# Final phase of the trunk: order of the last output-projection units, placement of the final-norm statistic, and the scaling and storing of the output

A Trainium2 kernel in raw Bass, reviewed for correctness before it was run.

## The reference

~~~python
import math
import jax, jax.numpy as jnp
from jax import lax
import numpy as np
D_MODEL = 2048
BATCH = 1
SEQ = 256
DEPTH = 2
CHUNK = 64
Q_BLOCK = 128
N_MIXERS = 2
MLA_HEADS = 16
Q_LORA = 512
KV_LORA = 512
NOPE_DIM = 128
ROPE_DIM = 64
V_DIM = 128
ROPE_THETA = 10000.0
SB_HEADS = 16
SB_HEAD_DIM = D_MODEL // SB_HEADS
N_MEM = 256
MEM_HEADS = 4
MEM_HEAD_DIM = 128
D_FF = 5632
CONV_W = 3
EPS = 1e-6
N_A = (DEPTH + 1) // 2
N_B = DEPTH // 2
kernel_name = "hybrid_mla_stickbreaking_convffn_trunk"
def _rmsnorm(x, g):
    xf = x.astype(jnp.float32)
    y = xf * lax.rsqrt(jnp.mean(xf * xf, axis=-1, keepdims=True) + EPS)
    return (y * g.astype(jnp.float32)).astype(x.dtype)
def _rope_tables(positions, dtype):
    inv_freq = ROPE_THETA ** (-jnp.arange(0, ROPE_DIM, 2, dtype=jnp.float32) / ROPE_DIM)
    ang = positions.astype(jnp.float32)[..., None] * inv_freq
    ang = jnp.concatenate([ang, ang], axis=-1)
    return jnp.cos(ang).astype(dtype), jnp.sin(ang).astype(dtype)
def _apply_rope(x, cos, sin):
    half = ROPE_DIM // 2
    rot = jnp.concatenate([-x[..., half:], x[..., :half]], axis=-1)
    return x * cos + rot * sin
def _sweep_query_blocks(block_fn, qs):
    b, h, s, _ = qs[0].shape
    nb = s // Q_BLOCK
    qb = tuple(q.reshape(b, h, nb, Q_BLOCK, q.shape[-1]).transpose(2, 0, 1, 3, 4) for q in qs)
    starts = jnp.arange(nb, dtype=jnp.int32) * Q_BLOCK
    out = lax.map(lambda a: block_fn(*a), (*qb, starts))
    return out.transpose(1, 2, 0, 3, 4).reshape(b, h, s, out.shape[-1])
def _mla(h, cos, sin, w_down, q_norm, w_uq, kv_norm, w_ukv, w_o):
    b, s, _ = h.shape
    down = h @ w_down
    c_q = _rmsnorm(down[..., :Q_LORA], q_norm)
    c_kv = _rmsnorm(down[..., Q_LORA:Q_LORA + KV_LORA], kv_norm)
    k_rope = _apply_rope(down[..., Q_LORA + KV_LORA:], cos, sin)
    q = (c_q @ w_uq).reshape(b, s, MLA_HEADS, NOPE_DIM + ROPE_DIM)
    q_nope = q[..., :NOPE_DIM].transpose(0, 2, 1, 3)
    q_rope = _apply_rope(q[..., NOPE_DIM:], cos[:, :, None], sin[:, :, None]).transpose(0, 2, 1, 3)
    kv = (c_kv @ w_ukv).reshape(b, s, MLA_HEADS, NOPE_DIM + V_DIM)
    k_nope = kv[..., :NOPE_DIM].transpose(0, 2, 1, 3)
    v = kv[..., NOPE_DIM:].transpose(0, 2, 1, 3)
    scale = 1.0 / math.sqrt(NOPE_DIM + ROPE_DIM)
    k_chunk = jnp.arange(s, dtype=jnp.int32) // CHUNK
    def block(qn, qr, start):
        sc = (jnp.einsum('bhqd,bhkd->bhqk', qn, k_nope)
              + jnp.einsum('bhqd,bkd->bhqk', qr, k_rope)).astype(jnp.float32) * scale
        q_chunk = (start + jnp.arange(Q_BLOCK, dtype=jnp.int32)) // CHUNK
        allowed = k_chunk[None, :] <= q_chunk[:, None]
        p = jax.nn.softmax(jnp.where(allowed, sc, -jnp.inf), axis=-1).astype(v.dtype)
        return jnp.einsum('bhqk,bhkd->bhqd', p, v)
    o = _sweep_query_blocks(block, (q_nope, q_rope))
    return o.transpose(0, 2, 1, 3).reshape(b, s, MLA_HEADS * V_DIM) @ w_o
def _stick_breaking(h, w_qkv, w_o):
    b, s, _ = h.shape
    qkv = (h @ w_qkv).reshape(b, s, 3, SB_HEADS, SB_HEAD_DIM).transpose(2, 0, 3, 1, 4)
    q, k, v = qkv[0], qkv[1], qkv[2]
    scale = 1.0 / math.sqrt(SB_HEAD_DIM)
    k_idx = jnp.arange(s, dtype=jnp.int32)
    def block(qb, start):
        z = jnp.einsum('bhqd,bhkd->bhqk', qb, k).astype(jnp.float32) * scale
        t_idx = start + jnp.arange(Q_BLOCK, dtype=jnp.int32)
        strict = k_idx[None, :] < t_idx[:, None]
        log_keep = jnp.where(strict, jax.nn.log_sigmoid(-z), 0.0)
        later = lax.cumsum(log_keep, axis=3, reverse=True) - log_keep
        a = jnp.where(strict, jnp.exp(jax.nn.log_sigmoid(z) + later), 0.0).astype(v.dtype)
        return jnp.einsum('bhqk,bhkd->bhqd', a, v)
    o = _sweep_query_blocks(block, (q,))
    return o.transpose(0, 2, 1, 3).reshape(b, s, SB_HEADS * SB_HEAD_DIM) @ w_o
def _mem_cross_attn(h, hm, w_q, w_kv, w_o):
    b, s, _ = h.shape
    q = (h @ w_q).reshape(b, s, MEM_HEADS, MEM_HEAD_DIM)
    kv = (hm @ w_kv).reshape(b, hm.shape[1], 2, MEM_HEADS, MEM_HEAD_DIM)
    sc = jnp.einsum('bqhd,bkhd->bhqk', q, kv[:, :, 0]).astype(jnp.float32) / math.sqrt(MEM_HEAD_DIM)
    p = jax.nn.softmax(sc, axis=-1).astype(h.dtype)
    o = jnp.einsum('bhqk,bkhd->bqhd', p, kv[:, :, 1])
    return o.reshape(b, s, MEM_HEADS * MEM_HEAD_DIM) @ w_o
def _conv_ffn(h, w_in, conv_w, conv_b, w_out):
    s = h.shape[1]
    u = h @ w_in
    pad = jnp.pad(u, ((0, 0), (CONV_W - 1, 0), (0, 0)))
    u = conv_b + sum(conv_w[j] * pad[:, j:j + s] for j in range(CONV_W))
    gate, up = u[..., :D_FF], u[..., D_FF:]
    return (jax.nn.silu(gate) * up) @ w_out
def setup_inputs(seed: int = 0) -> dict:
    key = jax.random.key(seed)
    ks = jax.random.split(key, 24)
    f32 = jnp.float32
    def w(k, shape, fan_in):
        return jax.random.normal(k, shape, f32) * (fan_in ** -0.5)
    def gain(k, shape):
        return 1.0 + 0.01 * jax.random.normal(k, shape, f32)
    D = D_MODEL
    return {
        "x": jax.random.normal(ks[0], (BATCH, SEQ, D), f32),
        "mem": jax.random.normal(ks[1], (BATCH, N_MEM, D), f32),
        "positions": jnp.broadcast_to(jnp.arange(SEQ, dtype=jnp.int32), (BATCH, SEQ)),
        "norm_mix": gain(ks[2], (DEPTH, D)),
        "norm_mem_q": gain(ks[3], (DEPTH, D)),
        "norm_mem_kv": gain(ks[4], (DEPTH, D)),
        "norm_ffn": gain(ks[5], (DEPTH, D)),
        "norm_final": gain(ks[6], (D,)),
        "mla_w_down": w(ks[7], (N_A, D, Q_LORA + KV_LORA + ROPE_DIM), D),
        "mla_q_norm": gain(ks[8], (N_A, Q_LORA)),
        "mla_w_uq": w(ks[9], (N_A, Q_LORA, MLA_HEADS * (NOPE_DIM + ROPE_DIM)), Q_LORA),
        "mla_kv_norm": gain(ks[10], (N_A, KV_LORA)),
        "mla_w_ukv": w(ks[11], (N_A, KV_LORA, MLA_HEADS * (NOPE_DIM + V_DIM)), KV_LORA),
        "mla_w_o": w(ks[12], (N_A, MLA_HEADS * V_DIM, D), MLA_HEADS * V_DIM),
        "sb_w_qkv": w(ks[13], (N_B, D, 3 * SB_HEADS * SB_HEAD_DIM), D),
        "sb_w_o": w(ks[14], (N_B, SB_HEADS * SB_HEAD_DIM, D), SB_HEADS * SB_HEAD_DIM),
        "mem_w_q": w(ks[15], (DEPTH, D, MEM_HEADS * MEM_HEAD_DIM), D),
        "mem_w_kv": w(ks[16], (DEPTH, D, 2 * MEM_HEADS * MEM_HEAD_DIM), D),
        "mem_w_o": w(ks[17], (DEPTH, MEM_HEADS * MEM_HEAD_DIM, D), MEM_HEADS * MEM_HEAD_DIM),
        "ffn_w_in": w(ks[18], (DEPTH, D, 2 * D_FF), D),
        "ffn_conv_w": w(ks[19], (DEPTH, CONV_W, 2 * D_FF), CONV_W),
        "ffn_conv_b": 0.02 * jax.random.normal(ks[20], (DEPTH, 2 * D_FF), f32),
        "ffn_w_out": w(ks[21], (DEPTH, D_FF, D), D_FF),
    }
def reference(x, mem, positions, norm_mix, norm_mem_q, norm_mem_kv, norm_ffn, norm_final,
              mla_w_down, mla_q_norm, mla_w_uq, mla_kv_norm, mla_w_ukv, mla_w_o,
              sb_w_qkv, sb_w_o, mem_w_q, mem_w_kv, mem_w_o,
              ffn_w_in, ffn_conv_w, ffn_conv_b, ffn_w_out):
    cos, sin = _rope_tables(positions, x.dtype)
    for i in range(DEPTH):
        h = _rmsnorm(x, norm_mix[i])
        j = i // N_MIXERS
        if i % N_MIXERS == 0:
            x = x + _mla(h, cos, sin, mla_w_down[j], mla_q_norm[j], mla_w_uq[j],
                         mla_kv_norm[j], mla_w_ukv[j], mla_w_o[j])
        else:
            x = x + _stick_breaking(h, sb_w_qkv[j], sb_w_o[j])
        x = x + _mem_cross_attn(_rmsnorm(x, norm_mem_q[i]), _rmsnorm(mem, norm_mem_kv[i]),
                                mem_w_q[i], mem_w_kv[i], mem_w_o[i])
        x = x + _conv_ffn(_rmsnorm(x, norm_ffn[i]), ffn_w_in[i], ffn_conv_w[i],
                          ffn_conv_b[i], ffn_w_out[i])
    return _rmsnorm(x, norm_final)
_drawn_inputs = setup_inputs
def setup_inputs(seed=0):
    import zlib
    import numpy as np
    out = dict(_drawn_inputs(seed))
    spreads = {}
    factors = {'norm_mix': 8.0,
     'norm_mem_q': 8.0,
     'norm_mem_kv': 8.0,
     'norm_ffn': 5.396,
     'norm_final': 5.573,
     'mla_q_norm': 8.0,
     'mla_kv_norm': 8.0,
     'ffn_conv_b': 2.817}
    for name, (base, spread) in spreads.items():
        noise = np.random.default_rng([zlib.crc32(name.encode()), seed]).standard_normal(out[name].shape)
        drawn = base * np.exp(spread * noise) if base else spread * noise
        out[name] = __import__('jax').numpy.asarray(drawn.astype(out[name].dtype))
    for name, factor in factors.items():
        out[name] = (out[name] * factor).astype(out[name].dtype)
    return out
~~~

## The kernel before

This version passed the check below.

Parts that the change does not touch are left out, as marked.

~~~python
import math
from contextlib import ExitStack
import numpy as np
import concourse.bass as bass
from concourse import mybir
D_MODEL, TOK, DEPTH = 2048, 256, 2
HEADS, HEAD_DIM, ROPE = 16, 128, 64
LORA = 512
MEM_HEADS = 4
D_FF = 5632
EPS = 1e-6
THETA = 10000.0
CHUNK = 64
P = 128
KT = D_MODEL // P
LT = LORA // P
FT = D_FF // P
GROUPS = FT // 4
TWO = 2
UNIT = 1024
RING = 4
AHEAD = RING - 1
PAIRS = HEADS // 2
BIG = -1.0e30
NORMS = ["mix0", "memq0", "memkv0", "ffn0", "mix1", "memq1", "memkv1", "ffn1", "final"]
GAIN = {n: i * KT for i, n in enumerate(NORMS)}
GAIN["cq"] = len(NORMS) * KT
GAIN["ckv"] = GAIN["cq"] + LT
CONV = GAIN["ckv"] + LT
INV_FREQ = CONV + DEPTH * 4 * 2 * FT
N_COLS = INV_FREQ + 1
# ... lines 32 to 34 left out
LAST_WHOLE = 3
# ... lines 36 to 78 left out
PLAN, PLAN_UNITS, CHUNK_END = stream_plan()
N_UNITS = PLAN["end"][0]
X_LOTS = [(0, 2), (2, 4), (4, 6), (6, 8), (8, 12), (12, 16)]
def x_lot(n):
    return next(c for c, (lo, hi) in enumerate(X_LOTS) if lo <= n < hi)
EARLY = {0: [("A", 0), ("A", 1)], 1: [("B", 0), ("A", 2)], 2: [("B", 1), ("A", 3)], 3: [("B", 2), ("B", 3)]}
EARLIER = {0: [("A", 0), ("A", 1), ("B", 0)], 1: [("A", 2), ("A", 3), ("B", 1)], 2: [("B", 2), ("B", 3)]}
SHORT = {0: [("A", 0), ("A", 1), ("B", 0), ("B", 1)], 1: [("A", 2), ("A", 3), ("B", 2), ("B", 3)]}
FFN_STEPS = {0: [("take", 0)], 1: [("taps", 0), ("take", 1)], 2: [("finish", 0), ("taps", 1)],
             3: [("finish", 1), ("take", 2)], 4: [("taps", 2), ("take", 3)], 5: [("finish", 2), ("taps", 3)],
             6: [("finish", 3)]}
WARM_UP = 8
STAT_AT = 2
FIRST_SUM = {0: (0, 1), 1: (2,), 2: (3,)}
COLUMN_NORMS = ("ckv", "memkv0", "mix1", "memkv1")
class At:
    def __init__(self, it=None, units=0, chunks=0, tiles=0, heads=0, products=0):
        self.it, self.units, self.chunks, self.tiles, self.heads, self.products = it, units, chunks, tiles, heads, products
    def _add(self, base, step):
        return base if self.it is None or step == 0 else self.it * step + base
    def unit(self, n): return self._add(n, self.units)
    def ring(self, n): return self._add(n, self.units // RING * 16)
    def chunk(self, n): return self._add(n, self.chunks)
    def tile(self, n): return self._add(n, self.tiles)
    def head(self, n): return self._add(n, self.heads)
    def product(self, n): return self._add(n, self.products)
    def pair(self, n): return self._add(n, self.heads // 2)
    def scaled(self, n): return self._add(n, self.heads * 2)
HERE = At()
def build(nc, stream, x_in, mem_in, pos_in, cols_in, mats_in, masks_in, out):
    f32, f32r, bf16, i32 = mybir.dt.float32, mybir.dt.float32r, mybir.dt.bfloat16, mybir.dt.int32
    ACT, ALU, AX = mybir.ActivationFunctionType, mybir.AluOpType, mybir.AxisListType
    ctx = ExitStack()
    with ctx:
        def sb(name, shape, dt=f32):
            return ctx.enter_context(nc.sbuf_tensor(name, shape, dt))
        def sem(name):
            return ctx.enter_context(nc.semaphore(name))
        w_raw = sb("w_raw", [P, RING, UNIT])
        w_hi = sb("w_hi", [P, RING, UNIT], f32r)
        w_lo = sb("w_lo", [P, RING, UNIT], f32r)
        x = sb("x", [P, KT, TOK])
        h = sb("h", [P, KT, 2 * TOK], f32r)
        act_at = nc.sbuf_base
        act = sb("act", [P, FT, 2 * TOK], f32r)
        HEAD_END = HEADS + 2 * LT
        attn = nc.alloc_sbuf_tensor_at("attn", [P, (FT - HEAD_END) * 2 * TOK], f32, offset=act_at + HEAD_END * 2 * TOK * 4)
        used = [0]
        def part(n):
            used[0] += n
            assert used[0] <= (FT - HEAD_END) * 2 * TOK
            return attn[:, used[0] - n:used[0]]
# ... lines 131 to 144 left out
        CROSS_SEGS, CROSS_SCALE = [(0, TOK), (TOK, 2 * TOK)], 1.0 / math.sqrt(HEAD_DIM)
        exact = nc.alloc_sbuf_tensor_at("exact", [P, 2 * 384 + 2 * P], f32r, offset=rope_at)
        sp_hi, sp_lo = exact[:, 0:384], exact[:, 384:768]
        NEG_TRI, NEG_ONES = exact[:, 768:768 + P], exact[:, 768 + P:768 + 2 * P]
# ... lines 149 to 170 left out
        IDENT, ONES_MEAN, ROT = (mats[:, i, :] for i in (0, 1, 4))
        MASK_ROWS, IDENT_BF = (masks[:, i * P:(i + 1) * P] for i in range(2))
        NEG_STRICT = masks[:, 2 * P:4 * P].rearrange("p (t n) -> p t n", t=2)
        MASK_COLS = masks[:, 4 * P:4 * P + 2 * CHUNK].rearrange("p (t n) -> p t n", t=2)
        banks = [ctx.enter_context(nc.psum_tensor(f"bank{i}", [P, 512], f32)) for i in range(8)]
# ... lines 176 to 219 left out
        conv_step = sem("conv_step")
        conv_done = sem("conv_done")
        gate_ready = sem("gate_ready")
        prod_ready = sem("prod_ready")
        prod_hi, prod_lo = sem("prod_hi"), sem("prod_lo")
        pads_zero = sem("pads_zero")
        first_added = sem("first_added")
        final_gained = sem("final_gained")
        last_squared = sem("last_squared")
        y_ready, y_pool = sem("y_ready"), sem("y_pool")
        y_stored, y_pool_stored = sem("y_stored"), sem("y_pool_stored")
        block = ctx.enter_context(nc.Block())
        NORM = {n: i for i, n in enumerate(
            ["mix0", "cq", "ckv", "memkv0", "memq0", "ffn0", "mix1", "memkv1", "memq1", "ffn1", "final"])}
        OP0, n_op = {}, 0
        for name in ("mix0", "cq", "ckv", "memv0_late", "memq0", "memv0", "ffn0", "mix1", "memkv1", "memq1", "memv1", "ffn1"):
            OP0[name] = n_op
            n_op += LT if name in ("cq", "ckv") else KT // 2 if name.startswith("memv") else KT
        X0 = {"memq0": 0, "ffn0": KT, "mix1": 2 * KT, "memq1": 3 * KT, "ffn1": 4 * KT, "final": 5 * KT}
        O0 = {"mix0": 0, "mem0": HEADS, "mix1": HEADS + MEM_HEADS, "mem1": 2 * HEADS + MEM_HEADS}
# ... lines 240 to 243 left out
        FFN_TILES = 2 * FT
# ... lines 245 to 248 left out
        KEYS_AT = {("cq", 6): (0, 1), ("cq", 7): (2, 3), ("ckv", 0): (4, 5), ("ckv", 1): (6, 7), ("ckv", 3): (8,), ("ckv", 4): (9,),
                   ("ckv", 5): (10,), ("ckv", 6): (11, 12), ("ckv", 7): (13,), ("memk0", 0): (14,), ("memk0", 1): (15,)}
        MEMORY_STAT = [7, 3]
        AGAIN = [range(0, KT // 2), range(KT // 2, KT)]
# ... lines 253 to 261 left out
            return k // 8 + 1
        def norm_loads(layer, c):
            return 6 + c // 2 if layer else 3 + c // 2
        def chunk_of(phase, unit, j):
            v = PLAN[phase][0] + unit
            before = CHUNK_END[v - 1] if v else 0
            return before + j + 1
        def last_squares(n):
            return (low, tot)[(n - KT + 4) // 2][:, n % 2, :]
        POOL_TILES = 6
        def y_tile(n):
            return attn[:, n * TOK:(n + 1) * TOK]
        def y_tiles(n):
            return attn[:, n * TOK:(n + 2) * TOK].rearrange("p (t n) -> p t n", t=2)
        STICK_Z, STICK_OUT, STICK_STAT = 0, 2, 3
        def stick_banks(e):
            return (4, 6) if e == 0 else (6, 4)
        @block.sync
        def _(sp):
            for s, (lo, hi) in enumerate(X_LOTS):
                sp.dma_start(x[:, lo:hi, :], x_in[lo:hi, :, :].rearrange("t p n -> p t n")).then_inc(x_landed[s], 16)
                if s < RING:
                    sp.dma_start(w_raw[:, s, :], stream[s, :, :]).then_inc(w_in[s], 16)
            rounds = (N_UNITS - RING) // RING
            with sp.Fori(0, rounds) as it:
                for s in range(RING):
                    sp.wait_ge(lo_split, it * RING + s + 1)
                    sp.dma_start(w_raw[:, s, :], stream[bass.ds(it * RING + (RING + s), 1), :, :].rearrange("a p n -> p (a n)")).then_inc(w_in[s], 16)
            for v in range(RING + rounds * RING, N_UNITS):
                sp.wait_ge(lo_split, v - RING + 1)
                sp.dma_start(w_raw[:, v % RING, :], stream[v, :, :]).then_inc(w_in[v % RING], 16)
            for n in range(POOL_TILES, KT, 2):
                sp.wait_ge(y_ready, n - POOL_TILES + 2)
                sp.dma_start(out[n:n + 2, :, :].rearrange("t p n -> p t n"), y_tiles(n)).then_inc(y_stored, 16)
            sp.wait_ge(y_stored, 16 * (KT - POOL_TILES) // 2)
            sp.wait_ge(y_pool_stored, 16 * POOL_TILES // 2)
        @block.gpsimd
        def _(pool):
            steps = [0]
            def step(ins):
                steps[0] += 1
                ins.then_inc(pool_steps, 1)
                pool.wait_ge(pool_steps, steps[0])
            def sum_squares(norm, n, count, tile):
                if n == 0:
                    if NORM[norm]:
                        pool.wait_ge(stat_done, NORM[norm])
                    step(nc.gpsimd.tensor_tensor(acc[:, :], tile, tile, ALU.mult))
                    return
# ... lines 311 to 313 left out
                else:
                    nc.gpsimd.tensor_tensor(acc[:, :], acc[:, :], sq[:, :], ALU.add).then_inc(squares_summed, 1)
            def load_mem(c):
                pool.dma_start(mem_ring[:, c % 2, :, :], mem_in[4 * c:4 * c + 4, :, :].rearrange("t p n -> p t n")).then_inc(mem_landed[c % 2], 16)
            def x_norm(norm, count=KT):
                for n in range(count):
                    pool.wait_ge(x_ready, X0[norm] + n + 1)
                    sum_squares(norm, n, count, x[:, n, :])
            def mem_norm(layer):
                norm = f"memkv{layer}"
                for c in range(4):
                    pool.wait_ge(mem_landed[c % 2], 16 * norm_loads(layer, c))
                    for t in range(4):
                        sum_squares(norm, 4 * c + t, KT, mem_ring[:, c % 2, t, :])
                    if c < 2:
                        if layer:
                            pool.wait_ge(op_lo, OP0[norm] + 4 * c + 4)
                        load_mem(c + 2)
            for n in range(KT):
# ... lines 333 to 335 left out
                if n == 13:
                    pool.wait_ge(key_lo, 4)
                    load_mem(2)
                pool.wait_ge(x_landed[x_lot(n)], 16)
                sum_squares("mix0", n, KT, x[:, n, :])
            pool.wait_ge(key_lo, 8)
            load_mem(3)
            for name in ("cq", "ckv"):
                for n in range(LT):
                    pool.wait_ge(latent_ready, (name == "ckv") * LT + n + 1)
                    sum_squares(name, n, LT, latent[:, (name == "ckv") * LT + n, :])
            pool.wait_ge(key_lo, KT)
            load_mem(0)
            load_mem(1)
            mem_norm(0)
            for c in range(2):
                pool.wait_ge(op_lo, OP0["memv0_late"] + 4 * c + 4)
                load_mem(c)
            x_norm("memq0")
            x_norm("ffn0")
            pool.wait_ge(prod_lo, FT)
            load_mem(0)
            load_mem(1)
            x_norm("mix1")
            mem_norm(1)
            x_norm("memq1")
            x_norm("ffn1")
            x_norm("final", KT - 4)
            pool.wait_ge(rstd_ready, NORM["final"] + 1)
            for n in range(POOL_TILES):
                pool.wait_ge(final_gained, n + 1)
                nc.gpsimd.tensor_tensor(y_tile(n), tmp[:, n * TOK:(n + 1) * TOK], rstd_x[:, 0:TOK], ALU.mult).then_inc(y_pool, 1)
        @block.scalar
        def _(a):
            def split(v, at=HERE):
                if v >= N_UNITS:
                    return
                s = v % RING
                a.wait_ge(w_in[s], at.ring(16 * (v // RING + 1)))
                if v >= RING:
                    a.wait_ge(chunks_done, at.chunk(CHUNK_END[v - RING]))
                nc.scalar.activation(w_hi[:, s, :], w_raw[:, s, :], ACT.Copy).then_inc(hi_split, 1)
            def take_low(t, bank, chunk, at=HERE):
                a.wait_ge(chunks_done, at.chunk(chunk))
                if t >= 2:
                    a.wait_ge(tile_summed, at.tile(t - 1))
                nc.scalar.activation(low[:, t % 2, :], banks[bank][:, TOK:2 * TOK], ACT.Copy).then_inc(low_copied, 1)
            def root(norm, dst):
                a.wait_ge(mean_ready, NORM[norm] + 1)
                w = norm_width(norm)
                nc.scalar.activation(norm_t[:, 0:w], norm_v[:, 0:w], ACT.Ln).then_inc(log_ready, 1)
                a.wait_ge(log_ready, NORM[norm] + 1)
                nc.scalar.activation(dst[:, 0:w], norm_t[:, 0:w], ACT.Exp, scale=-0.5).then_inc(root_ready, 1)
            def operand_hi(dst, src, gain, done=op_hi):
                nc.scalar.activation(dst, src, ACT.Identity, scale=cols[:, gain:gain + 1], bias=0.0).then_inc(done, 1)
            def first_keys(phase, l):
                for k in KEYS_AT.get((phase, l), ()):
                    a.wait_ge(mem_landed[k // 4 % 2], 16 * mem_loads(0, k, False))
                    operand_hi(kept_memory(0, k)[0][:, 0:TOK], mem_ring[:, k // 4 % 2, k % 4, :], GAIN["memkv0"] + k, key_hi)
            def x_hi(norm, n):
                a.wait_ge(x_ready, X0[norm] + n + 1)
                if norm != "final":
                    operand_hi(h[:, n, 0:TOK], x[:, n, :], GAIN[norm] + n)
                elif n < POOL_TILES:
                    nc.scalar.activation(tmp[:, n * TOK:(n + 1) * TOK], x[:, n, :], ACT.Identity,
                                         scale=cols[:, GAIN[norm] + n:GAIN[norm] + n + 1], bias=0.0).then_inc(final_gained, 1)
                elif n >= KT - 4:
                    nc.scalar.activation(last_squares(n), x[:, n, :], ACT.Square).then_inc(last_squared, 1)
            def residual_side(phase, norm, g, bank0, places):
                _, _, t0 = PLAN[phase]
                last = PLAN_UNITS[phase] - 1
                def side(l):
                    for kind, j in places.get(l, ()):
                        if kind == "A" and (in_one_part(phase) or two_sums(phase)):
                            continue
                        if kind == "A":
                            take_low(t0 + j, bank0 + j, chunk_of(phase, last, j))
# ... lines 413 to 415 left out
            def exps(s, segs, scale, bank, at=HERE, to=probs, behind=0):
# ... lines 417 to 419 left out
                for i, (lo, hi) in enumerate(segs):
                    ins = nc.scalar.activation(to[:, lo:hi], banks[bank][:, lo:hi], ACT.Exp, scale=scale,
                                               bias=neg_top[:, i:i + 1], accum_out=total[:, i:i + 1])
                ins.then_inc(exp_done, 1)
            def copy_pt(s, width, bank, at=HERE, to=probs_t):
                a.wait_ge(pt_done, at.head(s + 1))
                nc.scalar.activation(to[:, 0:width], banks[bank][:, 0:width], ACT.Copy).then_inc(pt_copied, 1)
            def head_hi(o, dst, bank, at=HERE):
                a.wait_ge(pv_done, at.head(o + 1))
                nc.scalar.activation(dst, banks[bank][:, 0:TOK], ACT.Copy).then_inc(o_hi, 1)
            def head_dst(head, at):
                if at.it is None:
                    return act[:, head, 0:TOK]
                return act[:, bass.ds(at.it * 4 + head, 1), 0:TOK].rearrange("p a n -> p (a n)")
            a.dma_start(cols[:, 0:KT], cols_in[:, 0:KT]).then_inc(gain_landed, 16)
            a.preload_act_table_set("natural_log_exp_and_others")
            a.wait_ge(gain_landed, 16)
# ... lines 437 to 487 left out
            SEGS, SOFT = [(0, P), (P, 3 * P)], 1.0 / math.sqrt(HEAD_DIM + ROPE)
# ... lines 489 to 618 left out
            def ffn(layer):
# ... lines 620 to 628 left out
                def tile_side(is_up, g, at, it):
# ... lines 630 to 632 left out
                    def linear(j):
                        n = first + j
                        a.wait_ge(u_ready, at.tile(n + 1))
# ... lines 636 to 638 left out
                    def finish(j):
# ... lines 640 to 645 left out
                        else:
                            a.wait_ge(conv_done, at.tile(first + j + 1))
# ... lines 648 to 693 left out
                stick_stage(2, at, no_side, True)
                stick_stage(3, at, no_side, True)
            memory(1, stick_tail())
            projections(1, {})
            ffn(1)
            side = residual_side("out1_3", "final", 3, half(4), EARLY)
            for l in range(4):
                side(l)
            root("final", rstd_x[:, :])
            for n in range(0, POOL_TILES, 2):
                a.wait_ge(y_pool, n + 2)
                a.dma_start(out[n:n + 2, :, :].rearrange("t p n -> p t n"), y_tiles(n)).then_inc(y_pool_stored, 16)
        @block.vector
        def _(dve):
            def split(v, at=HERE):
                if v >= N_UNITS:
                    return
                s = v % RING
                dve.wait_ge(hi_split, at.unit(v + 1))
                nc.vector.tensor_tensor(w_lo[:, s, :], w_raw[:, s, :], w_hi[:, s, :], ALU.subtract).then_inc(lo_split, 1)
            def take_sum(t, bank, at=HERE, to=None):
                to = tot[:, t % 2, :] if to is None else to
                dve.wait_ge(low_copied, at.tile(t + 1))
                nc.vector.tensor_tensor(to, low[:, t % 2, :], banks[bank][:, 0:TOK], ALU.add).then_inc(tile_summed, 1)
                dve.wait_ge(tile_summed, at.tile(t + 1))
                return to
            def whole(phase, unit, j, bank, at=HERE):
                dve.wait_ge(chunks_done, at.chunk(chunk_of(phase, unit, j)))
                return banks[bank][:, 0:TOK]
            def times_rstd(dst, src, rstd, scale=None):
                if scale is None:
                    return nc.vector.tensor_tensor(dst, src, rstd[:, 0:TOK], ALU.mult)
                return nc.vector.scalar_tensor_tensor(dst, src, scale, rstd[:, 0:TOK], ALU.mult, ALU.mult)
            def operand_lo(dst, src, gain, hi, op, hi_done=op_hi, done=op_lo):
                dve.wait_ge(hi_done, op + 1)
                nc.vector.scalar_tensor_tensor(dst, src, cols[:, gain:gain + 1], hi, ALU.mult, ALU.subtract).then_inc(done, 1)
            def first_keys(phase, l):
                for k in KEYS_AT.get((phase, l), ()):
# ... lines 732 to 736 left out
            def find_rstd(norm, dst, bank, ratio=1.0, col=0):
                i, w = NORM[norm], norm_width(norm)
                v, t, dst = norm_v[:, 0:w], norm_t[:, 0:w], dst[:, 0:w]
                dve.wait_ge(stat_done, i + 1)
                nc.vector.tensor_scalar(v, banks[bank][:, col:col + w], ratio, EPS, ALU.mult, ALU.add).then_inc(mean_ready, 1)
                dve.wait_ge(root_ready, i + 1)
                nc.vector.scalar_tensor_tensor(t, dst, -0.5, dst, ALU.mult, ALU.mult).then_inc(newton, 1)
                dve.wait_ge(newton, 2 * i + 1)
                nc.vector.tensor_tensor(t, t, v, ALU.mult).then_inc(newton, 1)
                dve.wait_ge(newton, 2 * i + 2)
                nc.vector.scalar_tensor_tensor(dst, t, 1.5, dst, ALU.add, ALU.mult).then_inc(rstd_ready, 1)
                dve.wait_ge(rstd_ready, i + 1)
            def residual_side(phase, norm, g, bank0, places):
                t0 = PLAN[phase][2]
                def side(l, kinds="AB"):
                    for kind, j in places.get(l, ()):
                        n = 4 * g + j
                        if kind not in kinds:
                            continue
                        if kind == "A":
                            if in_one_part(phase):
                                total_tile = whole(phase, PLAN_UNITS[phase] - 1, j, bank0 + j)
                            elif two_sums(phase):
                                dve.wait_ge(first_added, j + 1)
                                total_tile = whole(phase, PLAN_UNITS[phase] - 1, j, half(g) + j)
                            else:
                                total_tile = take_sum(t0 + j, bank0 + j)
                            nc.vector.tensor_tensor(x[:, n, :], x[:, n, :], total_tile, ALU.add).then_inc(x_ready, 1)
                        elif norm != "final":
                            x_lo(norm, 4 * g + j)
                return side
            def store_v(dst, bank0, width, rstd, phase, unit, at=HERE, col=0):
                dve.wait_ge(chunks_done, at.chunk(chunk_of(phase, unit, 1)))
                for t in range(2):
                    ins = nc.vector.tensor_scalar(dst(t), banks[bank0 + t][:, col:col + width], rstd[:, TOK + t:TOK + t + 1], None, ALU.mult)
                ins.then_inc(v_stored, 1)
            def row_tops(s, segs, scale, bank, at=HERE):
                dve.wait_ge(s_done, at.head(s + 1))
                for i, (lo, hi) in enumerate(segs):
                    ins = nc.vector.reduce_max(top[:, i:i + 1], banks[bank][:, lo:hi], AX.X)
                ins.then_inc(top_found, 1)
                dve.wait_ge(top_found, at.head(s + 1))
                nc.vector.tensor_scalar(neg_top, top, -scale, None, ALU.mult).then_inc(neg_top_ready, 1)
            def normalise(s, segs, at=HERE, to=probs):
                dve.wait_ge(exp_done, at.head(s + 1))
                nc.vector.reciprocal(inv, total).then_inc(inv_ready, 1)
                dve.wait_ge(inv_ready, at.head(s + 1))
                for i, (lo, hi) in enumerate(segs):
                    ins = nc.vector.tensor_scalar(to[:, lo:hi], to[:, lo:hi], inv[:, i:i + 1], None, ALU.mult)
                ins.then_inc(probs_ready, 1)
            def head_lo(o, dst, hi, bank, at=HERE):
                dve.wait_ge(o_hi, at.head(o + 1))
                nc.vector.tensor_tensor(dst, banks[bank][:, 0:TOK], hi, ALU.subtract).then_inc(o_lo, 1)
            def head_halves(head, at):
                if at.it is None:
# ... lines 792 to 794 left out
            table_steps = [0]
            def link(ins):
                table_steps[0] += 1
                ins.then_inc(rope_step, 1)
                dve.wait_ge(rope_step, table_steps[0])
            def rope_angle():
# ... lines 801 to 873 left out
            SEGS, SOFT = [(0, P), (P, 3 * P)], 1.0 / math.sqrt(HEAD_DIM + ROPE)
            ALL = slice(0, P)
# ... lines 876 to 1025 left out
            def ffn(layer):
# ... lines 1027 to 1034 left out
                def tile_side(is_up, g, at, it):
                    t0 = PLAN[f"{'up' if is_up else 'gate'}{layer}_{g}"][2]
                    first = n0 + 8 * g + 4 * is_up
                    def taps(j):
                        n, c = first + j, 4 * g + j + is_up * FT
                        dve.wait_ge(conv_ready, at.tile(n + 1))
                        nc.vector.scalar_tensor_tensor(conv[:, j % 2, :], u_ext[:, j % 2, 1:TOK + 1], conv_col(1, c, it),
                                                       conv[:, j % 2, :], ALU.mult, ALU.add).then_inc(conv_step, 1)
                        dve.wait_ge(conv_step, at.tile(n + 1))
                        nc.vector.scalar_tensor_tensor(conv[:, j % 2, :], u_ext[:, j % 2, 0:TOK], conv_col(0, c, it),
                                                       conv[:, j % 2, :], ALU.mult, ALU.add).then_inc(conv_done, 1)
                    def finish(j):
# ... lines 1047 to 1050 left out
                        dve.wait_ge(conv_done, at.tile(n + 1))
# ... lines 1052 to 1080 left out
                for g in range(1, 4):
                    phase, side = f"out{layer}_{g}", residual_side(f"out{layer}_{g - 1}", last_norm, g - 1, half(g), EARLY)
                    n, (v0, _, t0) = FT // 2, PLAN[phase]
                    for l in range(n):
                        split(v0 + l + AHEAD)
                        side(l)
                        if two_sums(phase):
                            for j in FIRST_SUM.get(l - (n - LAST_WHOLE), ()):
                                first_sum = take_sum(t0 + j, half(g + 1) + j)
                                nc.vector.tensor_tensor(x[:, 4 * g + j, :], x[:, 4 * g + j, :], first_sum, ALU.add).then_inc(first_added, 1)
            def no_side(l):
                pass
# ... lines 1093 to 1104 left out
                stick_stage(2, at, no_side, True)
                stick_stage(3, at, no_side, True)
            memory(1, stick_tail())
            projections(1, {}, {})
            ffn(1)
            side = residual_side("out1_3", "final", 3, half(4), EARLY)
            for l in range(4):
                side(l)
            find_rstd("final", rstd_x[:, :], half(4) + 3)
            for n in range(POOL_TILES, KT):
                nc.vector.scalar_tensor_tensor(y_tile(n), x[:, n, :], cols[:, GAIN["final"] + n:GAIN["final"] + n + 1],
                                               rstd_x[:, 0:TOK], ALU.mult, ALU.mult).then_inc(y_ready, 1)
        @block.tensor
        def _(pe):
            mm = nc.tensor.matmul
            def unit(v, ks, width, bank_of, operand, first, last, free=None, at=HERE, parts=2):
                s = v % RING
                pe.wait_ge(lo_split, at.unit(v + 1))
                for j in range(width // P):
                    if first and free:
                        free(j)
                    bank = banks[bank_of(j)]
                    for i, k in enumerate(ks):
                        c = i * width + j * P
                        a = operand(k)
                        if parts == 2:
                            mm(bank[:, :], w_hi[:, s, c:c + P], a, start=first and i == 0, stop=False)
                        else:
                            mm(bank[:, 0:TOK], w_hi[:, s, c:c + P], a[:, 0:TOK], start=first and i == 0, stop=False)
                            mm(bank[:, 0:TOK], w_hi[:, s, c:c + P], a[:, TOK:2 * TOK], start=False, stop=False)
                    for i, k in enumerate(ks):
                        c = i * width + j * P
                        a = operand(k)
                        ins = mm(bank[:, 0:TOK], w_lo[:, s, c:c + P], a[:, 0:TOK], start=False, stop=last and i == len(ks) - 1)
                    ins.then_inc(chunks_done, 1)
            def token_unit(v, ks, width, bank0, operand, first, last, free=None, at=HERE):
                s = v % RING
                pe.wait_ge(lo_split, at.unit(v + 1))
                if first and free:
                    free()
                for t in range(2):
                    bank = banks[bank0 + t][:, 0:width]
                    for i, k in enumerate(ks):
                        a = operand(k)
                        a_hi, a_lo = a[:, t * P:(t + 1) * P], a[:, TOK + t * P:TOK + (t + 1) * P]
                        wh, wl = w_hi[:, s, i * width:(i + 1) * width], w_lo[:, s, i * width:(i + 1) * width]
                        mm(bank, a_hi, wh, start=first and i == 0, stop=False)
                        mm(bank, a_hi, wl, start=False, stop=False)
                        ins = mm(bank, a_lo, wh, start=False, stop=last and i == len(ks) - 1)
                    ins.then_inc(chunks_done, 1)
            def from_h(k): return h[:, k, :]
            def from_act(k): return act[:, k, :]
            def from_cq(k): return act[:, HEADS + k, :]
            def from_ckv(k): return act[:, HEADS + LT + k, :]
            def stat(norm, bank, more=()):
                pe.wait_ge(squares_summed, NORM[norm] + 1)
                b = banks[bank]
                ins = mm(b[:, 0:TOK], ONES_MEAN, acc[:, :], start=True, stop=not more)
                for i, tile in enumerate(more):
                    pe.wait_ge(last_squared, i + 1)
                    ins = mm(b[:, 0:TOK], ONES_MEAN, tile, start=False, stop=i == len(more) - 1)
                if norm in COLUMN_NORMS:
                    for t in range(2):
                        ins = mm(b[:, TOK + t:TOK + t + 1], acc[:, t * P:(t + 1) * P], ONES_MEAN[:, 0:1], start=False, stop=True, skip_group_check=True)
                ins.then_inc(stat_done, 1)
            def summed(t, at=HERE):
                pe.wait_ge(tile_summed, at.tile(t + 1))
            def group(phase, ks_total, bank0, operand, free, ready=None, after=None, at=HERE, parts=2):
                v0 = PLAN[phase][0]
                n = ks_total // 2
# ... lines 1175 to 1182 left out
            def mla_scores(s, e, i, at):
# ... lines 1184 to 1190 left out
                late_keys = b.rearrange("p (t n) -> p t n", t=2)[:, :, CHUNK:P]
                mm(late_keys, MASK_ROWS, MASK_COLS, start=False, stop=True, skip_group_check=True).then_inc(s_done, 1)
            def transpose_probs(s, blocks, bank, at=HERE, of=probs):
                pe.wait_ge(probs_ready, at.head(s + 1))
                if s:
                    pe.wait_ge(pt_copied, at.head(s))
                for src, dst in blocks:
                    ins = nc.tensor.transpose(banks[bank][:, dst:dst + P], of[:, src:src + P], IDENT)
                ins.then_inc(pt_done, 1)
            def weigh_values(o, bank, v_of, first, second, cols2, ready, at=HERE, behind=0):
                ready()
                if o:
                    pe.wait_ge(o_lo, at.head(o - behind))
                b = banks[bank]
                mm(b[:, 0:TOK], v_of(0), first, start=True, stop=False)
                mm(b[:, cols2:TOK], v_of(1), second, start=False, stop=True).then_inc(pv_done, 1)
            CAUSAL_BLOCKS = [(0, 0), (P, P), (2 * P, 2 * P)]
            def mla_values(s, e, i, at=HERE):
# ... lines 1209 to 1371 left out
            def projections(layer, tail, taken):
# ... lines 1373 to 1429 left out
                def free_first(j):
                    if j == 0:
                        pe.wait_ge(v_stored, values_stored + 2)
                    elif j == 3:
                        pe.wait_ge(mean_ready, NORM[f"memq{layer}"] + 1)
                v0 = PLAN[f"memo{layer}_0"][0]
                pe.wait_ge(o_lo, o0 + 2)
# ... lines 1437 to 1442 left out
            def ffn(layer):
# ... lines 1444 to 1450 left out
                group(f"gate{layer}_0", KT, half(1), from_h, memo_taken(layer, 2), norm_ready(f"ffn{layer}"), ffn_stat)
                pe.wait_ge(mean_ready, NORM[f"ffn{layer}"] + 1)
                with pe.Fori(0, (GROUPS - 1) // TWO) as it:
                    at = At(it, units=TWO * 16, chunks=TWO * 64, tiles=TWO * 8, products=TWO * 4)
# ... lines 1455 to 1458 left out
                group(f"up{layer}_{GROUPS - 1}", KT, half(2), from_h, free_of(f"up{layer}_{GROUPS - 1}"))
                for g in range(4):
                    phase = f"out{layer}_{g}"
                    ready = (lambda k: pe.wait_ge(prod_lo, layer * FT + k + 1)) if g == 0 else None
                    if two_sums(phase):
                        v0, n = PLAN[phase][0], FT // 2
                        m = n - LAST_WHOLE
                        for l in range(m):
                            unit(v0 + l, (2 * l, 2 * l + 1), 4 * P, lambda j: half(g + 1) + j, from_act, l == 0, l == m - 1, free_of(phase))
                        for l in range(m, n):
                            unit(v0 + l, (2 * l, 2 * l + 1), 4 * P, lambda j: half(g) + j, from_act, l == m, l == n - 1,
                                 lambda j: summed(PLAN[f"out{layer}_{g - 1}"][2] + j), parts=1)
                    else:
                        group(phase, FT, half(g + 1), from_act, free_of(phase), ready, parts=1 if in_one_part(phase) else 2)
            pe.wait_ge(kr_zero, 1)
            for _ in range(WARM_UP):
                mm(banks[7][:, 0:TOK], kr_sb[:, 0, 0:P], kr_sb[:, 1, :], start=True, stop=True)
            group("cq", KT, 0, from_h, None, norm_ready("mix0"), parts=1)
            def first_stat(l):
                if l == STAT_AT:
                    pe.wait_ge(consts_landed, 48)
                    pe.wait_ge(squares_summed, 1)
                    mm(banks[0][:, TOK:2 * TOK], ONES_MEAN, acc[:, :], start=False, stop=True, skip_group_check=True).then_inc(stat_done, 1)
            group("ckv", KT, 4, from_h, None, after=first_stat, parts=1)
            first_memory()
            v0 = PLAN["krope"][0]
            for l in range(2):
                unit(v0 + l, tuple(range(8 * l, 8 * l + 8)), P, lambda j: 4, from_h, l == 0, l == 1,
                     lambda j: pe.wait_ge(latent_ready, LT + 1), parts=1)
            mla_stage(0, HERE, False)
            mla_stage(1, HERE, True)
# ... lines 1490 to 1502 left out
            stick_stage(0, HERE, False)
            stick_stage(1, HERE, True)
            with pe.Fori(0, PAIRS // 2 - 1) as it:
                at = At(it, units=24, chunks=48, tiles=8, heads=4, products=16)
                stick_stage(2, at, True)
                stick_stage(3, at, True)
            memory(1, stick_tail(), lambda j: summed(PLAN[f"sk{PAIRS - 1}"][2] + j), V0["mix1"] + PAIRS)
            projections(1, {}, lambda j: summed(PLAN["memk1"][2] + j))
            ffn(1)
            pe.wait_ge(first_added, 4)
            stat("final", half(4) + 3, [last_squares(n) for n in range(KT - 4, KT)])
def units_of(w, ks, n0, width):
    tiles = w.shape[0] // P
    w = w.reshape(tiles // ks, ks, P, w.shape[1])[:, :, :, n0:n0 + width]
    return w.transpose(0, 2, 1, 3).reshape(tiles // ks, P, ks * width)
def weight_stream(w):
    units = []
    for layer in range(DEPTH):
        j = layer // 2
        if layer % 2 == 0:
# ... lines 1523 to 1554 left out
def feature_columns(w):
# ... lines 1556 to 1562 left out
    rows.append(np.tile(inv_freq.astype(np.float32), 4))
# ... lines 1564 to 1580 left out
def kernel(**inputs):
# ... lines 1582 to 1587 left out
        "x_in": np.ascontiguousarray(w["x"][0].T.reshape(KT, P, TOK)),
        "mem_in": np.ascontiguousarray(w["mem"][0].T.reshape(KT, P, TOK)),
        "pos_in": np.ascontiguousarray(np.broadcast_to(w["positions"].astype(np.int32), (P, TOK))),
        "cols_in": feature_columns(w),
        "mats_in": constant_matrices(),
        "masks_in": constant_masks(bf16),
    }
    nc = bacc.Bacc("TRN2", target_bir_lowering=False, num_devices=1)
    args = [nc.dram_tensor(n, a.shape, mybir.dt.from_np(a.dtype), kind="ExternalInput").ap() for n, a in arrays.items()]
    out = nc.dram_tensor("out", (KT, P, TOK), mybir.dt.float32, kind="ExternalOutput").ap()
    build(nc, *args, out)
    r = run_bass_kernel_spmd(nc, [arrays], core_ids=[0])
    y = r.results[0]["out"]
    return np.ascontiguousarray(y.reshape(D_MODEL, TOK).T)[None]
~~~

## The change

The change shortens the tail after the last weight unit. The last three units of `out1_3` run tile by tile, so each residual tile is ready early, and the statistic matmul over the first twelve squared tiles moves in front of the last tile's products. ScalarE multiplies every final tile by its gain as soon as it is ready, into a `gained` buffer laid over the idle `h`. VectorE then needs only four wide multiplies by the reciprocal root, and four DMAs store the result in a partition-major output that the host transposes.

~~~diff
--- before.py
+++ after.py
@@ -117,8 +117,9 @@
         w_raw = sb("w_raw", [P, RING, UNIT])
         w_hi = sb("w_hi", [P, RING, UNIT], f32r)
         w_lo = sb("w_lo", [P, RING, UNIT], f32r)
         x = sb("x", [P, KT, TOK])
+        gained = nc.alloc_sbuf_tensor_at("gained", [P, KT, TOK], f32, offset=nc.sbuf_base)
         h = sb("h", [P, KT, 2 * TOK], f32r)
         act_at = nc.sbuf_base
         act = sb("act", [P, FT, 2 * TOK], f32r)
         HEAD_END = HEADS + 2 * LT
@@ -225,10 +226,9 @@
         pads_zero = sem("pads_zero")
         first_added = sem("first_added")
         final_gained = sem("final_gained")
         last_squared = sem("last_squared")
-        y_ready, y_pool = sem("y_ready"), sem("y_pool")
-        y_stored, y_pool_stored = sem("y_stored"), sem("y_pool_stored")
+        y_ready, y_stored = sem("y_ready"), sem("y_stored")
         block = ctx.enter_context(nc.Block())
         NORM = {n: i for i, n in enumerate(
             ["mix0", "cq", "ckv", "memkv0", "memq0", "ffn0", "mix1", "memkv1", "memq1", "ffn1", "final"])}
         OP0, n_op = {}, 0
@@ -267,13 +267,9 @@
             before = CHUNK_END[v - 1] if v else 0
             return before + j + 1
         def last_squares(n):
             return (low, tot)[(n - KT + 4) // 2][:, n % 2, :]
-        POOL_TILES = 6
-        def y_tile(n):
-            return attn[:, n * TOK:(n + 1) * TOK]
-        def y_tiles(n):
-            return attn[:, n * TOK:(n + 2) * TOK].rearrange("p (t n) -> p t n", t=2)
+        Y_LOTS = [(0, 2), (2, 6), (6, 11), (11, 16)]
         STICK_Z, STICK_OUT, STICK_STAT = 0, 2, 3
         def stick_banks(e):
             return (4, 6) if e == 0 else (6, 4)
         @block.sync
@@ -289,13 +285,12 @@
                     sp.dma_start(w_raw[:, s, :], stream[bass.ds(it * RING + (RING + s), 1), :, :].rearrange("a p n -> p (a n)")).then_inc(w_in[s], 16)
             for v in range(RING + rounds * RING, N_UNITS):
                 sp.wait_ge(lo_split, v - RING + 1)
                 sp.dma_start(w_raw[:, v % RING, :], stream[v, :, :]).then_inc(w_in[v % RING], 16)
-            for n in range(POOL_TILES, KT, 2):
-                sp.wait_ge(y_ready, n - POOL_TILES + 2)
-                sp.dma_start(out[n:n + 2, :, :].rearrange("t p n -> p t n"), y_tiles(n)).then_inc(y_stored, 16)
-            sp.wait_ge(y_stored, 16 * (KT - POOL_TILES) // 2)
-            sp.wait_ge(y_pool_stored, 16 * POOL_TILES // 2)
+            for i, (lo, hi) in enumerate(Y_LOTS):
+                sp.wait_ge(y_ready, i + 1)
+                sp.dma_start(out[:, lo:hi, :], gained[:, lo:hi, :]).then_inc(y_stored, 16)
+            sp.wait_ge(y_stored, 16 * len(Y_LOTS))
         @block.gpsimd
         def _(pool):
             steps = [0]
             def step(ins):
@@ -360,12 +355,8 @@
             mem_norm(1)
             x_norm("memq1")
             x_norm("ffn1")
             x_norm("final", KT - 4)
-            pool.wait_ge(rstd_ready, NORM["final"] + 1)
-            for n in range(POOL_TILES):
-                pool.wait_ge(final_gained, n + 1)
-                nc.gpsimd.tensor_tensor(y_tile(n), tmp[:, n * TOK:(n + 1) * TOK], rstd_x[:, 0:TOK], ALU.mult).then_inc(y_pool, 1)
         @block.scalar
         def _(a):
             def split(v, at=HERE):
                 if v >= N_UNITS:
@@ -395,13 +386,13 @@
             def x_hi(norm, n):
                 a.wait_ge(x_ready, X0[norm] + n + 1)
                 if norm != "final":
                     operand_hi(h[:, n, 0:TOK], x[:, n, :], GAIN[norm] + n)
-                elif n < POOL_TILES:
-                    nc.scalar.activation(tmp[:, n * TOK:(n + 1) * TOK], x[:, n, :], ACT.Identity,
+                else:
+                    if n >= KT - 4:
+                        nc.scalar.activation(last_squares(n), x[:, n, :], ACT.Square).then_inc(last_squared, 1)
+                    nc.scalar.activation(gained[:, n, :], x[:, n, :], ACT.Identity,
                                          scale=cols[:, GAIN[norm] + n:GAIN[norm] + n + 1], bias=0.0).then_inc(final_gained, 1)
-                elif n >= KT - 4:
-                    nc.scalar.activation(last_squares(n), x[:, n, :], ACT.Square).then_inc(last_squared, 1)
             def residual_side(phase, norm, g, bank0, places):
                 _, _, t0 = PLAN[phase]
                 last = PLAN_UNITS[phase] - 1
                 def side(l):
@@ -699,11 +690,8 @@
             side = residual_side("out1_3", "final", 3, half(4), EARLY)
             for l in range(4):
                 side(l)
             root("final", rstd_x[:, :])
-            for n in range(0, POOL_TILES, 2):
-                a.wait_ge(y_pool, n + 2)
-                a.dma_start(out[n:n + 2, :, :].rearrange("t p n -> p t n"), y_tiles(n)).then_inc(y_pool_stored, 16)
         @block.vector
         def _(dve):
             def split(v, at=HERE):
                 if v >= N_UNITS:
@@ -757,9 +745,10 @@
                             if in_one_part(phase):
                                 total_tile = whole(phase, PLAN_UNITS[phase] - 1, j, bank0 + j)
                             elif two_sums(phase):
                                 dve.wait_ge(first_added, j + 1)
-                                total_tile = whole(phase, PLAN_UNITS[phase] - 1, j, half(g) + j)
+                                dve.wait_ge(chunks_done, chunk_of(phase, PLAN_UNITS[phase] - LAST_WHOLE - 1, 3) + LAST_WHOLE * (j + 1))
+                                total_tile = banks[half(g) + j][:, 0:TOK]
                             else:
                                 total_tile = take_sum(t0 + j, bank0 + j)
                             nc.vector.tensor_tensor(x[:, n, :], x[:, n, :], total_tile, ALU.add).then_inc(x_ready, 1)
                         elif norm != "final":
@@ -1110,18 +1099,19 @@
             side = residual_side("out1_3", "final", 3, half(4), EARLY)
             for l in range(4):
                 side(l)
             find_rstd("final", rstd_x[:, :], half(4) + 3)
-            for n in range(POOL_TILES, KT):
-                nc.vector.scalar_tensor_tensor(y_tile(n), x[:, n, :], cols[:, GAIN["final"] + n:GAIN["final"] + n + 1],
-                                               rstd_x[:, 0:TOK], ALU.mult, ALU.mult).then_inc(y_ready, 1)
+            for lo, hi in Y_LOTS:
+                dve.wait_ge(final_gained, hi)
+                lot, rstd = bass.broadcast_tensor_aps(gained[:, lo:hi, :], rstd_x[:, 0:TOK].rearrange("p (t n) -> p t n", t=1))
+                nc.vector.tensor_tensor(lot, lot, rstd, ALU.mult).then_inc(y_ready, 1)
         @block.tensor
         def _(pe):
             mm = nc.tensor.matmul
-            def unit(v, ks, width, bank_of, operand, first, last, free=None, at=HERE, parts=2):
+            def unit(v, ks, width, bank_of, operand, first, last, free=None, at=HERE, parts=2, only=None):
                 s = v % RING
                 pe.wait_ge(lo_split, at.unit(v + 1))
-                for j in range(width // P):
+                for j in range(width // P) if only is None else (only,):
                     if first and free:
                         free(j)
                     bank = banks[bank_of(j)]
                     for i, k in enumerate(ks):
@@ -1155,15 +1145,12 @@
             def from_h(k): return h[:, k, :]
             def from_act(k): return act[:, k, :]
             def from_cq(k): return act[:, HEADS + k, :]
             def from_ckv(k): return act[:, HEADS + LT + k, :]
-            def stat(norm, bank, more=()):
+            def stat(norm, bank):
                 pe.wait_ge(squares_summed, NORM[norm] + 1)
                 b = banks[bank]
-                ins = mm(b[:, 0:TOK], ONES_MEAN, acc[:, :], start=True, stop=not more)
-                for i, tile in enumerate(more):
-                    pe.wait_ge(last_squared, i + 1)
-                    ins = mm(b[:, 0:TOK], ONES_MEAN, tile, start=False, stop=i == len(more) - 1)
+                ins = mm(b[:, 0:TOK], ONES_MEAN, acc[:, :], start=True, stop=True)
                 if norm in COLUMN_NORMS:
                     for t in range(2):
                         ins = mm(b[:, TOK + t:TOK + t + 1], acc[:, t * P:(t + 1) * P], ONES_MEAN[:, 0:1], start=False, stop=True, skip_group_check=True)
                 ins.then_inc(stat_done, 1)
@@ -1464,11 +1451,20 @@
                         v0, n = PLAN[phase][0], FT // 2
                         m = n - LAST_WHOLE
                         for l in range(m):
                             unit(v0 + l, (2 * l, 2 * l + 1), 4 * P, lambda j: half(g + 1) + j, from_act, l == 0, l == m - 1, free_of(phase))
-                        for l in range(m, n):
-                            unit(v0 + l, (2 * l, 2 * l + 1), 4 * P, lambda j: half(g) + j, from_act, l == m, l == n - 1,
-                                 lambda j: summed(PLAN[f"out{layer}_{g - 1}"][2] + j), parts=1)
+                        for j in range(4):
+                            for l in range(m, n):
+                                unit(v0 + l, (2 * l, 2 * l + 1), 4 * P, lambda j: half(g) + j, from_act, l == m, l == n - 1,
+                                     lambda j: summed(PLAN[f"out{layer}_{g - 1}"][2] + j), parts=1, only=j)
+                            if j == 2:
+                                pe.wait_ge(first_added, 4)
+                                pe.wait_ge(squares_summed, NORM["final"] + 1)
+                                mm(banks[half(4) + 3][:, 0:TOK], ONES_MEAN, acc[:, :], start=True, stop=False)
+                        for i in range(4):
+                            pe.wait_ge(last_squared, i + 1)
+                            ins = mm(banks[half(4) + 3][:, 0:TOK], ONES_MEAN, last_squares(KT - 4 + i), start=False, stop=i == 3)
+                        ins.then_inc(stat_done, 1)
                     else:
                         group(phase, FT, half(g + 1), from_act, free_of(phase), ready, parts=1 if in_one_part(phase) else 2)
             pe.wait_ge(kr_zero, 1)
             for _ in range(WARM_UP):
@@ -1508,10 +1504,8 @@
                 stick_stage(3, at, True)
             memory(1, stick_tail(), lambda j: summed(PLAN[f"sk{PAIRS - 1}"][2] + j), V0["mix1"] + PAIRS)
             projections(1, {}, lambda j: summed(PLAN["memk1"][2] + j))
             ffn(1)
-            pe.wait_ge(first_added, 4)
-            stat("final", half(4) + 3, [last_squares(n) for n in range(KT - 4, KT)])
 def units_of(w, ks, n0, width):
     tiles = w.shape[0] // P
     w = w.reshape(tiles // ks, ks, P, w.shape[1])[:, :, :, n0:n0 + width]
     return w.transpose(0, 2, 1, 3).reshape(tiles // ks, P, ks * width)
@@ -1593,9 +1587,9 @@
         "masks_in": constant_masks(bf16),
     }
     nc = bacc.Bacc("TRN2", target_bir_lowering=False, num_devices=1)
     args = [nc.dram_tensor(n, a.shape, mybir.dt.from_np(a.dtype), kind="ExternalInput").ap() for n, a in arrays.items()]
-    out = nc.dram_tensor("out", (KT, P, TOK), mybir.dt.float32, kind="ExternalOutput").ap()
+    out = nc.dram_tensor("out", (P, KT, TOK), mybir.dt.float32, kind="ExternalOutput").ap()
     build(nc, *args, out)
     r = run_bass_kernel_spmd(nc, [arrays], core_ids=[0])
     y = r.results[0]["out"]
-    return np.ascontiguousarray(y.reshape(D_MODEL, TOK).T)[None]
+    return np.ascontiguousarray(y.transpose(1, 0, 2).reshape(D_MODEL, TOK).T)[None]
~~~

## The check

The check is the build for the chip, then a run in the instruction-level simulator with its race detector on. The run must end, and the outputs must be finite and agree with the reference within bounds. The ways it can end:

A. it passes
B. a data race: two accesses to the same memory (SBUF, PSUM or DRAM) that nothing orders, a PSUM bank conflict among them
C. a semaphore race: a wait that different increments can meet, or an increment or clear that is not ordered with a wait and can change what the wait sees
D. deadlock or hang: instructions wait on each other for ever, whether the build finds the cycle, the simulator stops, or the run times out
E. NaN or inf turns up in an output or on the way
F. wrong values: finite, but they differ from the reference by more than the check allows
G. a read of memory that was never written or still holds another tile's data, or an access out of bounds
H. the build refuses the kernel: no space, an operand or instruction that the hardware rules do not allow, or a check of the builder such as low-precision accumulation
I. the chip stops the program with an error

## The review, before the run

**`gained` over `h`.** `gained` starts at `nc.sbuf_base` just before `h` is allocated. It takes 16·256·4 = 16 KiB of `h`'s 32 KiB, that is `h[:, 0:8, :]`.
- The last readers of `h` are the layer-1 gate and up matmuls.
- The first write to `gained` waits for `x_ready` at `X0["final"] + 1`. DVE raises that only after a sum gated on `chunks_done` of the last `out1_0` unit.
- PE completes matmuls in order, so every read of `h` is over by then. The DVE writes of the low half precede those reads through `op_lo`.
- The out phases read `act`, which `gained` does not touch.

The doubt here is the builder: the fixed-offset allocation must not move the base. The earlier `attn` and `exact` allocations use the same call, but over space already taken. If the base did move, `h` would sit 16 KiB higher and space could run out.

**Chunk counts.** FT = 44, so n = 22 and m = 19. The new order raises `chunks_done` three times for j=0, then three for j=1, and so on. Tile j is complete at `CHUNK_END` of unit 18 plus 3(j+1). The new wait is `chunk_of(phase, 22-3-1, 3) + 3*(j+1)`, which is the same number. The old wait through `whole` would have been wrong under this order, and it has been replaced. `start` falls on l==19 and `stop` on l==21 for each bank.

**Weight ring.** Units 19, 20 and 21 must stay resident together, and there are four slots. Splitting them waits for the chunks of units 15, 16 and 17, all in the first part. No unit follows, so no slot is refilled under the repeated reads.

**Statistic bank.** `banks[half(4) + 3]` held the first sum of tile 3. PE waits for `first_added` 4 before `start=True`, which covers both the ScalarE copy and the DVE add. The j=3 products go to `half(3) + 3`, another bank, so the open statistic group keeps its written-bits. The Trainium skill's PSUM page limits what a `start` clears to one bank and the quadrants written. `stat_done` still rises once for `final`, reaching 11.

**Deadlock.**
- At j==2 PE waits for `squares_summed` 11. Pool needs only x tiles 0 to 11, which come from `out1_0` to `out1_2`.
- `first_added` 4 depends on chunks up to unit 18.
- `last_squared` for tile 12+j needs only that tile's three units, all issued before the wait.
- ScalarE finishes the squares and gains before `root`. DVE reaches `final_gained` waits after `find_rstd`. No cycle.

**`low` and `tot` as squares.** Each square still follows `x_ready` of its tile, which follows `first_added` j+1 as before. `x` has no later writer when ScalarE reads it twice.

**Gained tiles and stores.** `EARLY` lists B0 to B3 in order, so `final_gained >= hi` means tiles 0 to hi-1 are written. All sixteen are written, and the lots (0,2), (2,6), (6,11), (11,16) cover them. `y_ready` rises once per lot against `i + 1`. The DMAs share `y_stored`, but only the full 64 is waited for, and nothing overwrites `gained` afterwards. The DMA page of the skill says only the full count proves that data landed.

**Shapes.** `rstd_x[:, 0:TOK]` becomes [P, 1, 256] and is broadcast over the lot. Input and output of the multiply have the same pattern, so the in-place form is plain elementwise. Both inputs start at partition 0. The output (P, KT, TOK), transposed to (KT, P, TOK) and reshaped, gives feature n·128+p, as before.

**Numerics.** (x·gain)·rstd replaces the same product on ten tiles. The mean sums the same sixteen squares.

**`only`.** The conditional iterable parses as intended, and `free(j)` still runs before each bank's first matmul.

**Least trust.** The allocation of `gained` ahead of `h`, then `two_sums`, whose body is not shown. It must hold for `out1_3` alone, as the old absolute `first_added` waits already required.

A 86%, B 4%, C 1%, D 2%, E 1%, F 2%, G 1%, H 3%, I 0%
Forecast: A

## The result

The version passed the check. It also gave the right result on a Trainium2 chip.

## Which parts matter

Each of these was run through the same check:

- the change without its part at lines 1159 to 1470 (from `def stat(norm, bank, more=()):`) of the kernel before: failed with a data race ("PsumBankConflict: PSUM bank conflict (core 0): DVE READ(bank4) and the earlier PE WRITE(bank4) both use PSUM bank 4, partitions 0-31, and nothing orders them: the earlier instruction is PE instruction #14145 and engine DVE is only synchronized with PE instructions through #14133. Two engines may not access one 2048-byte PSUM bank within the same 32-partition quadrant at the same time, reads included and whether or not their bytes overlap (here partitions 0-127 on PE and 0-127 on DVE): the bank is one single-ported RAM per partition and the hardware does ")

## Why

The change moves two things that have to be checked together, since the new wait is unsafe without the new order: the order in which PE finishes the last products, and the `chunks_done` count on which DVE reads each bank.

**Count against order.** Here n = 44 // 2 = 22 and m = 22 - 3 = 19. Call E the chunk count after unit 18, where each unit raises `chunks_done` four times. The new loops `for j in range(4):` and `for l in range(m, n):` finish tile j at E + 3(j + 1). DVE waits for `chunk_of(phase, PLAN_UNITS[phase] - LAST_WHOLE - 1, 3) + LAST_WHOLE * (j + 1)`, which is the same number. Nothing in the semaphore says which tile a chunk belonged to; only the loop order gives the count its meaning.

**The run with a part left out decides this.** With the PE part put back and the new DVE wait kept, the check failed: "DVE READ(bank4) and the earlier PE WRITE(bank4) both use PSUM bank 4, partitions 0-31, and nothing orders them". In the old order, E + 3 is unit 19's third tile, while tile 0 still has units 20 and 21 to come.

The numbers fit. A tile of one unit is six matmuls with `parts=1` (two `k`, two high products and one low product each). From unit 19's third tile to the end of unit 20's tile 0 is therefore 12 matmuls, and the report names #14133 and #14145. This assumes that the numbering counts matmuls alone, and that `half(3)` is 4, which the printed code does not show.

**Resident weights.** Tile 0 now needs units 19, 20 and 21 before tile 1 starts, and all three are read again for tiles 1 to 3. They occupy three of the four ring slots, and `if v >= N_UNITS:` stops any further split. With two slots, the split of unit 21 would wait for E + 4, which comes only in tile 1's pass, after PE has used unit 21. With two more units following in the four slots, the second would be split into unit 19's slot at E + 4, while tiles 2 and 3 still need unit 19 (neither was run).

**The statistic's bank.** `banks[half(4) + 3]` held the first sum of tile 3. PE waits for `first_added` 4 before the `start=True` matmul, so the DVE read that fed that sum is over. The j = 3 products, issued while the statistic group is open, go to `half(3) + 3`, another bank. In the same bank, their own `start` would have cleared the statistic's written-bits, as the Trainium skill's PSUM page describes (not run).

**No cycle through the statistic.** In PE's code, the wait for `squares_summed` comes after the j = 2 products and before those of j = 3. Pool's sum needs only `KT - 4` = 12 tiles, all from `out1_0` to `out1_2`. The `last_squared` waits come after every product of the phase. Placing all of them before the j = 3 products would have made PE wait for the square of tile 15, which needs those products (not run).

**`gained` over `h`.** ScalarE's first write waits for the first `x_ready` of the final norm. That follows an add which itself waits for the chunks of `out1_0`'s last unit. PE's reads of `h` come before those products.

**Output.** `dve.wait_ge(final_gained, hi)` covers every tile of a lot, because ScalarE produces tiles in order. `y_stored` is waited for only at the full 64. The output shape `(P, KT, TOK)` and the host's `transpose(1, 0, 2)` changed together.

Not settled by the printed code alone: whether the fixed-offset allocation leaves the base where it was. A pass fits an overlap with `h`. The other places rest on reading the code, since only the PE part was left out in a run.

## On a chip

The chip run shown gave the right result, but it leaves timing margins open: the Trainium skill's PSUM page says that near the edge of an overlap a colliding read can return wrong data without the error being raised. The assurance for the last banks is therefore the `chunks_done` arithmetic in the code together with the race detector's pass, not one correct run.

## The review in hindsight

The forecast was right, and the deciding step was the chunk count: "Tile j is complete at `CHUNK_END` of unit 18 plus 3(j+1)", matched against the new wait. The run with the PE part left out failed at that very pairing.

One sentence there is wrong: "The old wait through `whole` would have been wrong under this order". The old wait is for E + 8 + j + 1, that is E + 9, 10, 11 and 12, while the new order needs E + 3, 6, 9 and 12. Every old count is at least the needed one, so the old wait would have been late, not unsafe (by arithmetic; not run). The unsafe pairing is the opposite one, the new wait over the old order. Working out all four tiles in both directions would have shown this.

## What to carry to other kernels

When a change reorders the work that raises a counting semaphore, recompute each waiter's count against the new order, tile by tile. A count carries no tile's name: a smaller wait value that is exact for the new order let DVE read a bank still being accumulated when the old order was put back. Treat the producer's loop order and the consumer's wait as one edit.
